# A change to a kernel

A Trainium2 kernel in raw Bass. Each change is traced through the code before it is run; then its result is given, and at the end why.

## The inputs

From the reference program:

~~~python
D_MODEL = 1024
BATCH = 1
SEQ = 512
DEPTH = 1
DEC_BATCH = 8
DEC_SEQ = 1
PAST_LEN = 1024
PAGE_SIZE = 128
N_META = 16
N_HEADS = 8
HEAD_DIM = 64
ATTN_WIDTH = N_HEADS * HEAD_DIM
N_IDX_HEADS = 8
IDX_DIM = 64
TOPK_MAX = 256
N_BUCKETS = 32
MAX_DISTANCE = 128
POOL_WINDOWS = (2, 4, 8, 16)
POOL_GROUPS = 4
POOL_WIDTH = D_MODEL // 2
POOL_GROUP_DIM = POOL_WIDTH // POOL_GROUPS
POOL_STATE = 15
N_EXPERTS = 32
TOP_EXPERTS = 4
D_EXPERT = D_MODEL
SWIGLU_LIMIT = 7.0
SWIGLU_ALPHA = 1.702
MOE_BLOCK = 64
Q_BLOCK = 128
EPS = 1e-6
SEG_WIDTHS = (ATTN_WIDTH, ATTN_WIDTH, ATTN_WIDTH, N_IDX_HEADS * IDX_DIM, IDX_DIM, N_IDX_HEADS, POOL_WIDTH, D_MODEL, D_MODEL)
IN_WIDTH = sum(SEG_WIDTHS)
kernel_name = 'dsa_pool_moe_hybrid_step'
_drawn_inputs = setup_inputs
def setup_inputs(seed: int = 0) -> dict:
    key = jax.random.key(seed)
    ks = jax.random.split(key, 24)
    f32 = jnp.float32
    n_pages = PAST_LEN // PAGE_SIZE
    n_used = DEC_BATCH * n_pages
    n_pool = n_used + n_used // 4
    def nrm(k, shape, scale):
        return jax.random.normal(k, shape, f32) * scale
    return {
        'x_prompt': nrm(ks[0], (BATCH, SEQ, D_MODEL), 1.0),
        'x_sample': nrm(ks[1], (DEC_BATCH, DEC_SEQ, D_MODEL), 1.0),
        'cache_k': nrm(ks[2], (DEPTH, n_pool, PAGE_SIZE, N_HEADS, HEAD_DIM), 1.0),
        'cache_v': nrm(ks[3], (DEPTH, n_pool, PAGE_SIZE, N_HEADS, HEAD_DIM), 1.0),
        'cache_kidx': nrm(ks[4], (DEPTH, n_pool, PAGE_SIZE, IDX_DIM), 1.0),
        'state_pool': nrm(ks[5], (DEPTH, DEC_BATCH, POOL_STATE, POOL_WIDTH), 1.0),
        'page_table': jax.random.permutation(ks[6], n_pool)[:n_used].reshape(DEC_BATCH, n_pages).astype(jnp.int32),
        'meta_tokens': nrm(ks[7], (N_META, D_MODEL), 1.0),
        'rel_bias': nrm(ks[8], (N_BUCKETS, N_HEADS), 0.5),
        'g_mix': 1.0 + nrm(ks[9], (DEPTH, D_MODEL), 0.05),
        'w_in': nrm(ks[10], (DEPTH, D_MODEL, IN_WIDTH), D_MODEL ** -0.5),
        'w_pool_mix': nrm(ks[11], (DEPTH, POOL_GROUPS, POOL_GROUP_DIM, POOL_GROUP_DIM), POOL_GROUP_DIM ** -0.5),
        'pool_scale': 1.0 + nrm(ks[12], (DEPTH, POOL_WIDTH), 0.05),
        'w_br_attn': nrm(ks[13], (DEPTH, ATTN_WIDTH, D_MODEL), ATTN_WIDTH ** -0.5),
        'w_br_pool': nrm(ks[14], (DEPTH, POOL_WIDTH, D_MODEL), POOL_WIDTH ** -0.5),
        'w_out': nrm(ks[15], (DEPTH, D_MODEL, D_MODEL), D_MODEL ** -0.5),
        'g_ffn': 1.0 + nrm(ks[16], (DEPTH, D_MODEL), 0.05),
        'w_router': nrm(ks[17], (DEPTH, D_MODEL, N_EXPERTS), D_MODEL ** -0.5),
        'b_router': nrm(ks[18], (DEPTH, N_EXPERTS), 0.01),
        'w_gate_up': nrm(ks[19], (DEPTH, N_EXPERTS, D_MODEL, 2 * D_EXPERT), D_MODEL ** -0.5),
        'b_gate_up': nrm(ks[20], (DEPTH, N_EXPERTS, 2 * D_EXPERT), 0.01),
        'w_down': nrm(ks[21], (DEPTH, N_EXPERTS, D_EXPERT, D_MODEL), D_EXPERT ** -0.5),
        'b_down': nrm(ks[22], (DEPTH, N_EXPERTS, D_MODEL), 0.01),
        'g_final': 1.0 + nrm(ks[23], (D_MODEL,), 0.05),
    }
def setup_inputs(seed=0):
    import zlib
    import numpy as np
    out = dict(_drawn_inputs(seed))
    spreads = {}
    factors = {'b_gate_up': 8.0, 'b_down': 8.0}
    for name, (base, spread) in spreads.items():
        noise = np.random.default_rng([zlib.crc32(name.encode()), seed]).standard_normal(out[name].shape)
        drawn = base * np.exp(spread * noise) if base else spread * noise
        out[name] = jnp.asarray(drawn.astype(out[name].dtype))
    for name, factor in factors.items():
        out[name] = (out[name] * factor).astype(out[name].dtype)
    return out
~~~

## The kernel

This version passes the check below. Parts that the changes do not touch are left out, as marked.

~~~python
from contextlib import ExitStack
import concourse.bass as bass
import numpy as np
from concourse import mybir
F32 = mybir.dt.float32
BF16 = mybir.dt.bfloat16
I32 = mybir.dt.int32
U32 = mybir.dt.uint32
ALU = mybir.AluOpType
ACT = mybir.ActivationFunctionType
AX = mybir.AxisListType
POOL = mybir.EngineType.Pool
SP = mybir.EngineType.SP
P = 128
D = 1024
KD = D // P
META, SEQ, NS = 16, 512, 8
NP_ = META + SEQ
NT = NP_ + NS
HALF = NT // 2
NTILE = 5
# ... lines 22 to 31 left out
NE, TOPE = 32, 4
CAP = 96
SLOTS = 128
GRP = 32
PASSES = -(-NT // CAP)
SELS = NE + 1
ROUNDS = 3
SEG = 512
# ... lines 40 to 53 left out
def build_step(nc, xT, xnat, consts, g_mix, w_mt, w_wi, w_v, w_mix, pool_scale, w_bra, w_brp, w_out,
# ... lines 55 to 58 left out
    with ctx:
        def sb(name, shape, dt=F32):
            return ctx.enter_context(nc.sbuf_tensor(name, shape, dt))
        def sem(name):
            return ctx.enter_context(nc.semaphore(name))
        def dram(name, shape, dt=F32):
            return nc.dram_tensor(name, shape, dt).ap()
# ... lines 66 to 72 stand in the diff
        KI = sb("region_ki", [P, NT])
        WR = sb("region_w", [P, 4 * 1024])
        cst = sb("cst", [P, C_W])
        ones = sb("ones", [P, P])
# ... lines 77 to 86 left out
        idx_i = [sb(f"idx_i{n}", [P, 1], I32) for n in range(2)]
        cnt_i = sb("cnt_i", [1, 8], I32)
        pt_sb = sb("pt_sb", [1, NS * NPAGE], I32)
        choices = sb("choices", [P, NTILE * SELS * 3])
# ... lines 91 to 97 stand in the diff
            v = region[:, at:at + n]
            names = "abcd"[:len(shape)]
            if len(shape) == 1:
                return v
            return v.rearrange(f"p ({' '.join(names)}) -> p {' '.join(names)}", **dict(zip(names[1:], shape[1:])))
        def slot(n):
            return n * RING
# ... lines 105 to 108 left out
        tokid = cst[:, C_TOK:C_TOK + NTILE]
        trash = cst[:, C_TRASH:C_TRASH + 1]
# ... lines 111 to 123 left out
        attnT = part(X1, 0, 4, NT)
        kiT = KI[:, :]
        vN = part(VN, 0, NTILE, AW)
        wring = part(WR, 0, 4, 1024)
# ... lines 128 to 135 stand in the diff
        wi_sb = part(W6, slot(2) + 3824, KD, H)
        vexp = part(W6, slot(2) + 2208, 2, AW)
        pt = [part(W6, slot(2) + 512 * n, 512) for n in range(4)]
        causal0 = part(W6, slot(2) + 2048, P)
# ... lines 140 to 158 left out
        wo = [part(W6, slot(n), KD, 512) for n in range(2)]
        def xn(t):
            return part(QK, D * t, D) if t < 4 else part(VN, 0, D)
# ... lines 162 to 169 stand in the diff
        rt_log = part(WR, 2048, NTILE, NE)
        rt_eq = part(WR, 2208, NTILE, TOPE, NE)
        rt_eg = part(WR, 2848, NTILE, TOPE, NE)
        rt_m = part(WR, 3488, NTILE, NE)
        rt_g = part(WR, 3648, NTILE, NE)
        rt_e = part(WR, 3808, NTILE, 8)
# ... lines 176 to 189 stand in the diff
        up_t = [part(XR, 2176 + 4 * SEG * n + SEG, SEG) for n in range(2)]
        sg_t = [part(XR, 2176 + 4 * SEG * n + 2 * SEG, SEG) for n in range(2)]
        act_t = [part(XR, 2176 + 4 * SEG * n + 3 * SEG, SEG) for n in range(2)]
        yf = part(W6, 0, NTILE, D)
# ... lines 194 to 209 left out
        gcol = [small(206 + n) for n in range(2)]
        spare = small(208)
        unused = [small(209 + n) for n in range(2)]
        top_v = part(WR, 3936, NTILE, 8)
        top_i = part(WR, 3976, NTILE, 8).bitcast(U32)
        PS = ctx.enter_context(nc.psum_tensor("PS", [P, 8, 512], F32))
        PSF = PS[:, :, :].rearrange("p a b -> p (a b)")
        def bank(n, w=512, at=0):
            return PSF[:, 512 * n + at:512 * n + at + w]
# ... lines 219 to 221 left out
        PTB = [bank(2), bank(3)]
        L_g = [bank(4, 256), bank(5, 256)]
        L_n = [bank(6, 1)[0:32], bank(7, 1)[0:32]]
# ... lines 225 to 239 stand in the diff
        kv_full = [sem(f"kv_full{n}") for n in range(2)]
        r_full = [sem(f"ring_full{n}") for n in range(6)]
        gath = [sem(f"gathered{n}") for n in range(2)]
# ... lines 243 to 258 left out
        def link(eng, ins, name, count):
            count[0] += 1
            ins.then_inc(S[name], 1)
            eng.wait_ge(S[name], count[0])
        block = ctx.enter_context(nc.Block())
        @block.sync
        def _(sp):
            def item(n):
                if n >= 4:
                    sp.wait_ge(S["proj_done"], job_of(n - 4) + 1)
# ... lines 269 to 276 left out
            def pages(n):
                if n >= 2:
                    sp.wait_ge(S["kvu"], n - 1)
# ... lines 280 to 282 left out
                for j, page in enumerate(found):
                    sp.dma_start(kv[n % 2][:, j, :], cache[bass.ds(page, 1)].rearrange("a p x -> (a p) x")).then_inc(kv_full[n % 2], 16)
# ... lines 285 to 287 left out
            sp.dma_start(gmix_sb, g_mix).then_inc(S["gmix_in"], 16)
            sp.dma_start(pt_sb[:, :], page_table).then_inc(S["small_in"], 16)
            sp.dma_start(psc_sb, pool_scale).then_inc(S["small_in"], 16)
            sp.dma_start(wi_sb, w_wi).then_inc(S["small_in"], 16)
# ... lines 292 to 306 stand in the diff
            sp.dma_start(strip, bias_strip).then_inc(S["strip_in"], 16)
            sp.wait_ge(S["dots_ready"], len(DOTS))
            sp.wait_ge(S["zi_set"], 16 * 16)
            sp.dma_start(o_state, state[:, 1:, :]).then_inc(S["out_done"], 16)
# ... lines 311 to 317 stand in the diff
            sp.wait_ge(S["dots_ready"], len(DOTS) + 1)
            sp.dma_start(bias_sb, bias_s).then_inc(S["bias_in"], 16)
# ... lines 320 to 324 left out
            sp.dma_start(o_kT, kT).then_inc(S["out_done"], 16)
            sp.dma_start(o_kiT, kiT[0:64, :]).then_inc(S["out_done"], 16)
            sp.wait_ge(S["pool_done"], PG)
            sp.dma_start(o_v[0:4 * P].rearrange("(t p) x -> p t x", p=P), vN[:, 0:4, :]).then_inc(S["out_done"], 16)
            sp.dma_start(o_v[4 * P:NT], vN[0:TAIL, 4, :]).then_inc(S["vtail_out"], 16)
            sp.wait_ge(S["vtail_out"], 16)
            for b in range(NS):
                sp.dma_start(vexp[8 * (b % 4):8 * (b % 4) + 8, b // 4, :], o_v[NP_ + b].partition_broadcast(8)).then_inc(S["vnew_in"], 16)
# ... lines 333 to 337 left out
            def ring_load(c, e):
                if c < 4:
                    src = w_gu[bass.ds(e, 1), c].rearrange("a p x -> (a p) x")
                else:
# ... lines 342 to 348 stand in the diff
            sp.wait_ge(S["ao_taken"], NTILE)
            for n in range(N_MT + 4 + 3 * KD, ITEMS):
                item(n)
            for t in range(NTILE):
                sp.dma_start(xn(t)[0:TROWS[t]], xnat[t * P:t * P + TROWS[t]]).then_inc(S["xn_in"], 16)
            for c in range(2, 6):
                ring_load(c, 0)
            sp.wait_ge(S["proj_done"], J_A + KD)
            sp.dma_start(gffn, g_ffn.partition_broadcast(P)).then_inc(S["late_in"], 16)
            sp.dma_start(gfin, g_final.partition_broadcast(P)).then_inc(S["late_in"], 16)
            sp.dma_start(rt_br, b_router.partition_broadcast(P)).then_inc(S["late_in"], 16)
            for t in range(NTILE):
                sp.wait_ge(S["dve_taken"], KD + t + 1)
                sp.dma_start(y_acc[t * P:t * P + TROWS[t]], xn(t)[0:TROWS[t]]).then_inc(S["acc_init"], 16)
                sp.wait_ge(S["hf_done"], t + 1)
                sp.dma_start(h_rows[t * P:t * P + TROWS[t]], hf(t)[0:TROWS[t]]).then_inc(S["acc_init"], 16)
            for c in range(2):
                ring_load(c, 0)
# ... lines 367 to 373 stand in the diff
                    sp.wait_ge(S["round_done"], (b * NE + e - 1) * ROUNDS + 1)
                    ring_load(0, e)
                    sp.wait_ge(S["round_done"], (b * NE + e - 1) * ROUNDS + 2)
# ... lines 377 to 384 stand in the diff
            experts(0, 1)
            sp.wait_ge(S["cnt_ready"], 1)
            most = sp.value_load(cnt_i[0:1, 0:1], min_val=0, max_val=NT)
# ... lines 388 to 393 left out
            for t in range(NTILE):
                sp.wait_ge(S["fin_y"], t + 1)
                sp.dma_start(o_y[t * P:t * P + TROWS[t]], yf[0:TROWS[t], t, :]).then_inc(S["out_done"], 16)
            sp.wait_ge(S["out_done"], 16 * (4 + NTILE))
        @block.gpsimd
        def _(po):
            n = [0]
            po.wait_ge(S["cst_in"], 16)
            po.memset(ones[:, :], 1.0).then_inc(S["ones_set"], 1)
            po.memset(eps_t, EPS).then_inc(S["eps_set"], 1)
            po.wait_ge(S["ones_set"], 1)
# ... lines 405 to 407 left out
            for b in range(NS):
                _, found = nc.values_load_multi_w_load_instructions(pt_sb[0:1, NPAGE * b:NPAGE * b + NPAGE], [POOL], min_val=0, max_val=NPOOL - 1)
                for g, page in enumerate(found):
                    lo = 64 * (b % 2)
                    po.dma_start(kidx[lo:lo + 64, b // 2, g * PAGE:g * PAGE + PAGE], cache_kiT[bass.ds(page, 1)].rearrange("a p x -> (a p) x"))\
                        .then_inc(S["kidx_in"], 16)
# ... lines 414 to 422 left out
                po.tensor_copy(kidx[64 * r:64 * r + 64, :, PAST], kiT[64 * r:64 * r + 64, NP_ + r:NT:2]).then_inc(S["kinew_set"], 1)
# ... lines 424 to 429 left out
            po.tensor_scalar(wblk[0:64], wsel, wcol[0:64], None, ALU.mult).then_inc(S["wblk_done"], 1)
# ... lines 431 to 443 left out
            for g in range(PG):
# ... lines 445 to 454 left out
                link(po, po.tensor_tensor(sd, pT[:, g, PAD + NP_:PAD + NT], st[:, :, 14], ALU.add), "po_step", n)
                for k in range(2, w):
                    link(po, po.tensor_tensor(sd, sd, st[:, :, 15 - k], ALU.add), "po_step", n)
                link(po, po.tensor_tensor(src[:, PAD:2 * PAD], src[:, PAD:2 * PAD], rcnt[:, g, :], ALU.mult), "po_step", n)
                link(po, po.tensor_scalar(src[:, 2 * PAD:], src[:, 2 * PAD:], 1.0 / w, None, ALU.mult), "po_step", n)
                po.dma_start(o_pT[:, g, :], pT[:, g, PAD + NP_ - 15:PAD + NT]).then_inc(S["ztmp_in"], 16)
                po.wait_ge(S["ztmp_in"], 16 * (g + 1))
                po.tensor_tensor(pT[:, g, PAD:], src[:, PAD:], pT[:, g, PAD:], ALU.subtract).then_inc(S["pool_done"], 1)
                po.wait_ge(S["pool_done"], g + 1)
# ... lines 464 to 468 left out
            po.wait_ge(S["qz_done"], 1)
            po.memset(qT[0:64], 0.0).then_inc(S["qz_zero"], 1)
            po.wait_ge(S["qz_zero"], 1)
            for d in range(KD):
                po.wait_ge(S["act_taken"], J_GATE + 3 * d + 2)
                po.tensor_tensor(sbb[:, d, :], sbb[:, d, :], btmp, ALU.mult).then_inc(S["b_mult"], 1)
                po.wait_ge(S["b_mult"], d + 1)
# ... lines 476 to 480 left out
            for i, (t, h) in enumerate(HEADS):
                if i == 1:
                    po.wait_ge(S["attn_s_done"], 2)
                if h == 0 and t:
                    po.wait_ge(S["mask_done"], t)
                if i >= 2:
                    po.wait_ge(S["lgp_done"], i - 1)
                r, w = ROWS[t], KEYS[t]
                m = causal0 if t == 0 else score[:, SCORE_AT[t]:SCORE_AT[t] + w]
                po.tensor_tensor(mb[i % 2][0:r, 0:w], m[0:r], strip[0:r, h, 512 - P * t:512 - P * t + w], ALU.add)\
                    .then_inc(S["mb_done"], 1)
                po.wait_ge(S["mb_done"], i + 1)
            po.wait_ge(S["m_done"], KD)
            link(po, po.memset(zrow[0:CAP], 0.0), "po_step", n)
            for a in range(2):
                po.dma_start(y_acc[NT:NT + CAP, 512 * a:512 * a + 512], zrow[0:CAP]).then_inc(scat[a], 16)
                po.wait_ge(scat[a], 16)
# ... lines 498 to 510 stand in the diff
                with po.Fori(0, NE // 2) as i:
                    for u in range(2):
# ... lines 513 to 519 left out
                        po.sem_inc(S["pool_may"], 1)
                        po.indirect_dma_start(y_acc, bass.IndirectOffsetOnAxis(ap=idx_i[u][0:CAP, :], axis=0),
                                              ysc[u][0:CAP], None, compute_op=ALU.add).then_inc(scat[u], 16)
# ... lines 523 to 532 left out
        def _(act):
            def take(j, dst, src, func=ACT.Copy, scale=1.0):
                act.wait_ge(S["proj_done"], j + 1)
# ... lines 536 to 545 left out
            act.wait_ge(S["proj_done"], 1)
# ... lines 547 to 654 left out
            def experts(b):
                hTe_out(b * SELS + 1)
                with act.Fori(0, NE // 2) as i:
                    for u in range(2):
                        e = i * 2 + u
                        ne = b * NE + e
# ... lines 661 to 690 left out
        def _(pe):
# ... lines 692 to 913 left out
            def hf_turn(t):
                r = TROWS[t]
                if t:
                    pe.wait_ge(S["hfT_taken"], t)
                pe.wait_ge(S["hf_done"], t + 1)
                for k in range(KD):
                    mm = pe.transpose(PSF[:, 3072 + r * k:3072 + r * k + r], hf(t)[0:r, P * k:P * k + P], ident[0:r, 0:r])
                mm.then_inc(S["hfT_ready"], 1)
            def route(t):
                r = TROWS[t]
                pe.wait_ge(S["hfT_taken"], t + 1)
                if t >= 2:
                    pe.wait_ge(S["log_taken"], t - 1)
                for k in range(KD):
                    mm = pe.matmul(bank(4 + t % 2, NE)[0:r], hfT[t % 2][:, k, 0:r], wr_sb[:, k, :], start=(k == 0), stop=(k == KD - 1))
                mm.then_inc(S["router_ready"], 1)
            for t in range(NTILE):
# ... lines 931 to 935 left out
                mm.then_inc(S["proj_done"], 1)
# ... lines 937 to 943 left out
            pe.wait_ge(S["m_ready"], 1)
            pe.matmul(bank(6, NE * NTILE), tri, rt_m.rearrange("p t e -> p (t e)"), start=True, stop=False)
            pe.matmul(bank(6, NE * NTILE), ones[:, :], rt_before[:, 0:NTILE, :].rearrange("p t e -> p (t e)"), start=False, stop=True)
            pe.matmul(bank(6, NE, NE * NTILE), ones[:, :], rt_before[:, NTILE, :], start=True, stop=True).then_inc(S["rank_ready"], 1)
            pe.wait_ge(S["gtr_ready"], 1)
            for t in range(4):
                pe.transpose(bank(7, P, P * t)[0:NE], rt_g[:, t, :], ident)
            pe.wait_ge(S["log_taken"], NTILE)
            pe.transpose(bank(5, P)[0:NE], rt_g[:, 4, :], ident).then_inc(S["gtr_ready"], 1)
# ... lines 953 to 959 stand in the diff
                pe.wait_ge(gath[u], half * 16)
                for k in range(KD):
                    mm = pe.transpose(bank(5 + k // 4, CAP, CAP * (k % 4)), xg[u][0:CAP, P * k:P * k + P], ident[0:CAP, 0:CAP])
                mm.then_inc(S["xt_ready"], 1)
            def weights(c):
# ... lines 965 to 975 stand in the diff
                    for j, (q, g) in enumerate(((0, 0), (0, 1), (0, 2), (1, 2))):
                        pe.matmul(bank(3)[GRP * j:GRP * j + GRP], actT[:, k, GRP * g:GRP * g + GRP], w_dn[:, k, 512 * q:512 * q + 512],
                                  start=(k == 0), stop=(k == KD - 1))
            def down_rest(ks):
                for k in ks:
                    for j, (q, g) in enumerate(((2, 0), (2, 1), (3, 0), (3, 1))):
                        mm = pe.matmul(bank(4, 256)[GRP * j:GRP * j + GRP], actT[:, k, GRP * g:GRP * g + GRP], w_dn[:, k, 256 * q:256 * q + 256],
                                       start=(k == 0), stop=(k == KD - 1))
                mm.then_inc(S["down_done"], 1)
            def experts(b):
# ... lines 986 to 999 stand in the diff
                        pe.wait_ge(r_full[2], (ne + 1) * 16)
                        pe.wait_ge(r_full[3], (ne + 1) * 16)
                        gu_round(bank(1), ((2, 0), (2, 1), (2, 2), (3, 2)))
                        gu_round(bank(2), ((1, 0), (1, 1), (3, 0), (3, 1)))
                        pe.wait_ge(S["act_full"], ne * 2 + 1)
# ... lines 1005 to 1011 left out
                        pe.wait_ge(S["actT_ready"], ne * 2 + 1)
                        pe.wait_ge(S["y_ready"], ne + 1)
                        pe.wait_ge(r_full[4], (ne + 1) * 16)
                        down_wide(range(4))
                        pe.wait_ge(S["act_full"], ne * 2 + 2)
# ... lines 1017 to 1020 left out
                        pe.wait_ge(S["actT_ready"], ne * 2 + 2)
                        pe.wait_ge(r_full[5], (ne + 1) * 16)
# ... lines 1023 to 1031 left out
            pe.wait_ge(S["bd_in"], 16)
            pe.wait_ge(S["gT_done"], 1)
            for t in range(NTILE):
# ... lines 1035 to 1038 left out
                mm.then_inc(S["gb_ready"], 1)
        @block.vector
        def _(dve):
            n = [0]
            L = lambda ins: link(dve, ins, "dve_step", n)
            dve.memset(pT[:, :, 0:PAD], 0.0)
            dve.memset(pool_a[:, 0:PAD], 0.0)
# ... lines 1046 to 1057 stand in the diff
            for k in range(KD):
                dve.scalar_tensor_tensor(out=hT[:, k, :], in0=x_in[:, k, :], scalar=gmix_sb[:, k:k + 1], in1=KI[:, :],
                                         op0=ALU.mult, op1=ALU.mult).then_inc(S["h_done"], 1)
            dve.wait_ge(S["act_taken"], J_WI + 1)
            for i, (t, h) in enumerate(DOTS):
                dve.wait_ge(S["relu_done"], i + 1)
# ... lines 1064 to 1066 left out
                if h == 0:
                    dve.tensor_scalar(sc, rl, wi_nat[0:r, t, h:h + 1], None, ALU.mult).then_inc(S["acc_done"], 1)
                else:
                    dve.wait_ge(S["acc_done"], i)
                    dve.scalar_tensor_tensor(out=sc, in0=rl, scalar=wi_nat[0:r, t, h:h + 1], in1=sc,
                                             op0=ALU.mult, op1=ALU.add).then_inc(S["acc_done"], 1)
            dve.wait_ge(S["dots_ready"], len(DOTS) + 2)
            dve.tensor_copy(score_s[0:NS], PSF[0:NS, 4 * 512:4 * 512 + KEYS_S]).then_inc(S["sidx_taken"], 1)
            dve.wait_ge(S["sidx_taken"], 1)
# ... lines 1076 to 1080 left out
            dve.tensor_scalar(score_s[0:NS], score_s[0:NS], (NONCAUSAL + TAKEN) / 2, OUT, ALU.is_gt, ALU.mult).then_inc(S["smask_done"], 1)
            dve.wait_ge(S["Lqk_done"], 1)
            dve.wait_ge(S["slot5_set"], 1)
            dve.wait_ge(S["bias_in"], 16)
# ... lines 1085 to 1088 left out
            dve.tensor_reduce(mx2, lg_s, AX.X, ALU.max).then_inc(S["lgs_done"], 1)
            dve.wait_ge(S["mxT_ready"], 1)
            L(dve.tensor_reduce(mq, bank(7, P)[0:2].rearrange("g (j x) -> g x j", j=4), AX.X, ALU.max))
            dve.tensor_scalar(mq4.rearrange("g (j x) -> g j x", j=4), mq.unsqueeze(1).broadcast_to([2, 4, 32]), -1.0, None, ALU.mult)\
                .then_inc(S["mq_done"], 1)
            dve.wait_ge(S["mb_ready"], 1)
            dve.tensor_copy(nmx2, bank(7, 2, P)).then_inc(S["nmax_s"], 1)
# ... lines 1096 to 1100 left out
                dve.tensor_scalar(sc, sc, (NONCAUSAL + TAKEN) / 2, OUT, ALU.is_gt, ALU.mult).then_inc(S["mask_done"], 1)
# ... lines 1102 to 1105 left out
                dve.tensor_scalar(lg_s[:, g, :], lg_s[:, g, :], rs2[:, g:g + 1], None, ALU.mult).then_inc(S["ps_norm"], 1)
# ... lines 1107 to 1130 left out
                dve.tensor_scalar(p, p, rsum[0:ROWS[t], i:i + 1], None, ALU.mult).then_inc(S["p_norm"], 1)
            for i, (t, h) in enumerate(HEADS):
# ... lines 1133 to 1135 left out
                if i >= 4:
                    dve.wait_ge(S["pt_ready"], i - 3)
                dve.tensor_tensor_reduce(lg[i % 4][0:r, 0:w], SB_[i % 2][0:r, 0:w], mb[i % 2][0:r, 0:w], -1.0, 3.0e38,
                                         ALU.add, ALU.min, nmax[0:r, i:i + 1]).then_inc(S["lgp_done"], 1)
# ... lines 1140 to 1142 left out
            dve.wait_ge(S["b_mult"], KD)
            for d in range(KD):
                j = J_A + d
                dve.wait_ge(S["proj_done"], j + 1)
                m = sga[:, d, :].rearrange("p (a b) -> p a b", a=2)
                dve.tensor_tensor(m, PB[j % 2][:, :, 0:HALF], m, ALU.mult).then_inc(S["dve_taken"], 1)
                dve.wait_ge(S["dve_taken"], d + 1)
                dve.tensor_tensor(sga[:, d, :], sga[:, d, :], sbb[:, d, :], ALU.add).then_inc(S["m_done"], 1)
            def norm_rows(t):
                r = TROWS[t]
                dve.wait_ge(S["row_ms"], 2 * t + 2)
                L(dve.reciprocal(rms[0:r, t:t + 1], rms[0:r, t:t + 1]))
                dve.scalar_tensor_tensor(out=hf(t)[0:r], in0=xn(t)[0:r], scalar=rms[0:r, t:t + 1], in1=gffn[0:r],
                                         op0=ALU.mult, op1=ALU.mult).then_inc(S["hf_done"], 1)
            def find(t):
                r = TROWS[t]
                dve.wait_ge(S["router_ready"], t + 1)
                dve.tensor_tensor(rt_log[0:r, t, :], bank(4 + t % 2, NE)[0:r], rt_br[0:r], ALU.add).then_inc(S["log_taken"], 1)
                dve.wait_ge(S["log_taken"], t + 1)
                L(dve.max(out=top_v[:, t, :], in_=rt_log[:, t, :]))
                L(dve.max_index(out=top_i[:, t, :], in_max=top_v[:, t, :], in_values=rt_log[:, t, :]))
            dve.wait_ge(S["xn_in"], 16 * NTILE)
            for t in range(NTILE):
                j, r = J_WO + t, TROWS[t]
                dve.wait_ge(S["proj_done"], j + 1)
                x1 = xn(t)[0:r].rearrange("p (a b) -> p a b", a=2)
                dve.tensor_tensor(x1, PB[j % 2][0:r], x1, ALU.add).then_inc(S["dve_taken"], 1)
                if t == 0:
                    dve.wait_ge(S["late_in"], 48)
# ... lines 1172 to 1179 stand in the diff
            find(NTILE - 2)
            find(NTILE - 1)
            L(dve.tensor_copy(rt_e, top_i[:, :, :]))
            dve.tensor_tensor(rt_w, top_v[:, :, 0:TOPE], top_v[:, :, 0:1].broadcast_to([P, NTILE, TOPE]), ALU.subtract).then_inc(S["sel_ready"], 1)
# ... lines 1184 to 1188 left out
            for t in range(NTILE):
                ins = dve.tensor_tensor(rt_before[:, t + 1, :], rt_before[:, t, :], rt_m[:, t, :], ALU.add)
                if t < NTILE - 1:
                    L(ins)
            ins.then_inc(S["m_ready"], 1)
            dve.wait_ge(S["sel_ready"], 2)
            L(dve.tensor_reduce(sum4, rt_w, AX.X, ALU.add))
            L(dve.reciprocal(sum4, sum4))
            L(dve.tensor_tensor(rt_w, rt_w, sum4.unsqueeze(2).broadcast_to([P, NTILE, TOPE]), ALU.mult))
# ... lines 1198 to 1204 stand in the diff
                                       op0=ALU.add, op1=ALU.mult))
            L(dve.tensor_scalar(posv[:, :, 0:NE], rt_eg[:, :, 0, :], -1.0, None, ALU.add))
            L(dve.tensor_reduce(rt_cnt[0:1, 0:1], bank(6, NE, NE * NTILE)[0:1], AX.X, ALU.max))
# ... lines 1208 to 1210 left out
            dve.sem_inc(S["cnt_ready"], 1)
            dve.wait_ge(S["gtr_ready"], 2)
            dve.wait_ge(S["hfT_ready"], NTILE)
# ... lines 1214 to 1231 stand in the diff
                with dve.Fori(0, NE // 2) as i:
# ... lines 1233 to 1263 stand in the diff
            experts(0)
            with dve.Fori(1, PASSES) as b:
                with dve.If(b * CAP < most):
                    dve.tensor_scalar(iota_b, iota_b, float(CAP), None, ALU.add).then_inc(S["slots_moved"], 1)
                    dve.wait_ge(S["slots_moved"], b)
                    experts(b)
            def fin_row(t):
# ... lines 1271 to 1273 left out
                dve.scalar_tensor_tensor(out=yf[0:r, t, :], in0=yf[0:r, t, :], scalar=rms2[0:r, t:t + 1], in1=gfin[0:r],
                                         op0=ALU.mult, op1=ALU.mult).then_inc(S["fin_y"], 1)
            for t in range(NTILE):
                r = TROWS[t]
                dve.wait_ge(yf_full[t], 16)
                dve.wait_ge(S["gb_ready"], t + 1)
                y2 = yf[0:r, t, :].rearrange("p (a b) -> p a b", a=2)
                dve.tensor_tensor(y2, PB[t % 2][0:r], y2, ALU.add).then_inc(S["fin_gb"], 1)
# ... lines 1282 to 1308 left out
def kernel(**inputs):
# ... lines 1310 to 1318 left out
    w_mt = np.concatenate([tiles(qi), tiles(np.concatenate([ki, ki], axis=1)), tiles(k), tiles(q), tiles(p), gates])
    def rows4(w):
        return w.reshape(4, P, KD, P).transpose(2, 1, 0, 3).reshape(KD, P, 512)
# ... lines 1322 to 1327 stand in the diff
        "consts": constants(),
        "g_mix": x["g_mix"][0].reshape(KD, P).T,
        "w_mt": w_mt.reshape(-1, P, KD * P),
# ... lines 1331 to 1333 left out
        "pool_scale": x["pool_scale"][0].reshape(PG, P).T,
        "w_bra": rows4(x["w_br_attn"][0]),
        "w_brp": rows4(x["w_br_pool"][0]),
# ... lines 1337 to 1343 stand in the diff
        "g_ffn": x["g_ffn"][0],
        "g_final": x["g_final"],
# ... lines 1346 to 1375 left out
~~~

## The check

Each version is built for the chip and then run in the instruction-level simulator with its race detector on. The run must end, and the outputs must be finite and agree with the reference within bounds. A version can fail by a data race, a semaphore race, a deadlock, NaN or inf, wrong values, a read of memory that it has not written, or a refusal by the build. The simulator fills memory that was never written with NaN and refuses most reads of bytes that still belong to an earlier tile. The race detector takes semaphore waits and drains, with what follows from them, as order. Queue order serves between TensorE's matmuls and transposes, except in the row-tile case below; on another engine it does not order a compute instruction's write after an earlier compute instruction's read, whatever the distance. It also counts as data races, when nothing orders them, two engines on one PSUM bank and 32-partition quadrant, reads included; two matmuls from different row tiles of one tiling mode into one bank and quadrant; and two Pool instructions in which different Q7 cores both read or both write the same 16 partitions, the cores being counted from each operand's start partition. A wait on an engine's compute instruction covers its earlier compute instructions. Most reads of SBUF or PSUM bytes last written under another tensor's name are refused, padding included.

## Change 1, to the kernel above

~~~diff
--- before.py
+++ after.py
@@ -66,7 +66,6 @@
         y_acc = dram("y_acc", (NT + CAP, D))
         h_rows = dram("h_rows", (NT + CAP, D))
         wi_row = dram("wi_row", (NS, H))
-        b_terms = dram("b_terms", (3, NE, 2 * D), BF16)
         W6 = sb("weight_ring", [P, 6 * RING])
         X1 = sb("region_x1", [P, KD * NT])
         X2 = sb("region_x2", [P, KD * NT])
@@ -91,7 +90,7 @@
         with ExitStack() as early:
             HR, QK, QI, VN = [early.enter_context(nc.sbuf_tensor(name, [P, n], F32)) for name, n in
                               (("region_h", KD * NT), ("region_qk", 8 * NT), ("region_qi", 4 * NT), ("region_v", NTILE * AW))]
-        XR = sb("region_experts", [P, 2176 + 9 * SEG])
+        XR = sb("region_experts", [P, 2176 + 14 * SEG])
         actT = sb("act_turned", [P, KD, CAP])
         def part(region, at, *shape):
             n = int(np.prod(shape))
@@ -128,8 +127,6 @@
         w_v_sb = part(W6, slot(5), KD, AW)
         kv = [part(W6, slot(n), NPAGE, AW) for n in range(2)]
         pT = part(W6, slot(2), PG, PAD + NT)
-        b_nat = part(W6, slot(1), SEG)
-        b_cut = [part(W6, slot(1) + SEG + SEG // 2 * n, SEG // 2).bitcast(BF16) for n in range(3)]
         pool_a = part(W6, slot(2) + 2208, PAD + NT)
         pool_b = part(W6, slot(2) + 2760, PAD + NT)
         mix_sb = part(W6, slot(2) + 3312, PG, P)
@@ -162,8 +159,6 @@
         def hf(t):
             return part(X2, D * t, D) if t < 4 else part(VN, D, D)
         zrow = part(VN, 2 * D, 512)
-        b_rows = part(VN, 0, D).bitcast(BF16)
-        pick3 = part(VN, 2 * D, GRP // 2).bitcast(BF16)
         hfT = [part(QI, n * 1024, KD, P) for n in range(2)]
         gffn = part(WR, 0, D)
         gfin = part(WR, D, D)
@@ -176,14 +171,16 @@
         rt_w = part(WR, 3848, NTILE, TOPE)
         rt_br = part(WR, 3872, NE)
         rt_cnt = part(WR, 3904, NE)
-        rt_before = part(XR, 0, NTILE + 1, NE)
+        rt_before = part(XR, 1024, NTILE + 1, NE)
         posv = part(X1, 4 * D, NTILE, SELS)
-        gx = part(choices, 0, NTILE, SELS, 3)
+        gx = choices[:, :].bitcast(BF16).rearrange("p (t e x) -> p t e x", t=NTILE, e=SELS)
         gT = part(X2, 700, NTILE, P)
         bd_sb = part(X2, 1340, D)
         xg = [part(X1, D * n, D) for n in range(2)]
         ysc = [part(X1, D * (2 + n), D) for n in range(2)]
-        cmpm = [part(XR, NTILE * SLOTS * n, NTILE, SLOTS) for n in range(2)]
+        cmpm = [part(XR, NTILE * SLOTS // 2 * n, NTILE * SLOTS // 2).bitcast(BF16).rearrange("p (t s) -> p t s", t=NTILE) for n in range(2)]
+        b_rows = part(XR, 2176 + 8 * SEG, ROUNDS * SEG)
+        b_wide = part(XR, 2176 + 11 * SEG, ROUNDS, SEG)
         hTe = part(XR, 1280, KD, CAP)
         iota_b = part(XR, 2048, SLOTS)
         gate_t = [part(XR, 2176 + 4 * SEG * n, SEG) for n in range(2)]
@@ -225,15 +222,15 @@
         O_g = [bank(5), bank(6)]
         AO = [bank(4), bank(5)]
         names = """Lqk_done acc_done acc_init actT_ready act_full act_taken all_added ao_taken as_ready
-        attn_s_done b_kept b_mult b_rows_in b_split bd_in bgu_in bias_in causal_done clamp_done cmp_ready
+        attn_s_done b_mult b_rows_in b_wide_done bd_in bias_in biased causal_done clamp_done cmp_ready
         cnt_ready cst_in dots_ready down_done dve_step dve_taken eps_set exp_done exps_done fin_gb fin_rs
-        fin_sq fin_y gT_done gated gb_ready gmix_in gtr_ready hTe_ready h_done hfT_ready hfT_taken hf_done
-        idx_ready kidx_in kinew_set kvu late_in lgp_done lgs_done log_taken m_done m_ready mask_done mb_done
-        mb_ready mq_done mxT_ready nmax_s og_ready om_done ones_set out_done p_norm po_step pool_done pool_may
-        pool_pad proj_done psT_ready ps_norm pt_ready pt_taken ptz_done pv_pair qi_zero qz_done qz_zero
-        rank_ready relu_done round_done router_ready row_ms rows_zero s_ready sel_ready sidx_taken sig_done
+        fin_sq fin_y gT_done gated gb_ready gcol_set gmix_in gtr_ready hTe_ready h_done hfT_ready hfT_taken
+        hf_done idx_ready kidx_in kinew_set kvu late_in lgp_done lgs_done log_taken m_done m_ready mask_done
+        mb_done mb_ready mq_done mxT_ready nmax_s og_ready om_done ones_set out_done p_norm po_step pool_done
+        pool_may pool_pad proj_done psT_ready ps_norm pt_ready pt_taken ptz_done pv_pair qi_zero qz_done
+        qz_zero rank_ready relu_done round_done router_ready row_ms s_ready sel_ready sidx_taken sig_done
         slot5_set slot_ready slots_moved small_in smask_done sq_done stT_in strip_in sums_ready turned
-        unused_done up_done vnew_in vtail_out wblk_done wcol_in wi_out wo0_in wo1_in wv_in xn_in xt_ready
+        unused_done up_full vnew_in vtail_out wblk_done wcol_in wi_out wo0_in wo1_in wv_in xn_in xt_ready
         y_ready zero_rows zi_set zq_done zq_zero ztmp_in""".split()
         S = {n: sem(n) for n in names}
         w_full = [sem(f"w_full{n}") for n in range(4)]
@@ -292,15 +289,11 @@
             sp.dma_start(mix_sb, w_mix).then_inc(S["small_in"], 16)
             sp.dma_start(wr_sb[:, :, :], w_router).then_inc(S["small_in"], 16)
             sp.dma_start(bias_new, bias_n).then_inc(S["small_in"], 16)
-            sp.dma_start(b_nat, b_gu).then_inc(S["bgu_in"], 16)
             for n in range(4):
                 item(n)
             sp.wait_ge(S["small_in"], 96)
             sp.wait_ge(S["h_done"], KD)
             sp.dma_start(stT, stateT).then_inc(S["stT_in"], 16)
-            sp.wait_ge(S["b_split"], 3)
-            for n in range(3):
-                sp.dma_start(b_terms[n].rearrange("e (c x) -> (e c) x", x=SEG), b_cut[n]).then_inc(S["b_kept"], 16)
             sp.dma_start(w_v_sb, w_v).then_inc(S["wv_in"], 16)
             for n in range(4, 9):
                 item(n)
@@ -311,7 +304,6 @@
             for n in range(9, 12):
                 item(n)
             pages(0)
-            sp.wait_ge(S["b_kept"], 48)
             pages(1)
             for n in range(12, N_MT):
                 item(n)
@@ -342,7 +334,7 @@
                     src = w_down[bass.ds(e, 1), c - 4].rearrange("a p x -> (a p) x")
                 sp.dma_start(W6[:, slot(c):slot(c + 1)], src).then_inc(r_full[c], 16)
             def bias_load(e):
-                sp.dma_start(b_rows[0:3, :], b_terms[:, bass.ds(e, 1), :].rearrange("t a x -> t (a x)")).then_inc(S["b_rows_in"], 16)
+                sp.dma_start(b_rows[0:P:GRP, :], b_gu[bass.ds(e, 1)].rearrange("a j x -> (a j) x")).then_inc(S["b_rows_in"], 16)
             sp.wait_ge(S["kvu"], 2 * NS)
             sp.dma_start(wo[0], w_out[0]).then_inc(S["wo0_in"], 16)
             sp.dma_start(wo[1], w_out[1]).then_inc(S["wo1_in"], 16)
@@ -367,7 +359,7 @@
             sp.wait_ge(S["acc_init"], 16 * 2 * NTILE)
             sp.wait_ge(S["hfT_ready"], NTILE)
             sp.dma_start(bd_sb[0:NE], b_down).then_inc(S["bd_in"], 16)
-            sp.wait_ge(S["rows_zero"], 1)
+            sp.wait_ge(S["gT_done"], 1)
             bias_load(0)
             def experts(b, first):
                 with sp.Fori(first, NE) as e:
@@ -377,8 +369,9 @@
                     ring_load(2, e)
                     sp.wait_ge(S["round_done"], (b * NE + e - 1) * ROUNDS + 3)
                     ring_load(1, e)
+                    ring_load(3, e)
+                    sp.wait_ge(S["b_wide_done"], b * NE + e)
                     bias_load(e)
-                    ring_load(3, e)
                     for c in range(2):
                         sp.wait_ge(S["down_done"], (b * NE + e - 1) * 2 + c + 1)
                         ring_load(4 + c, e)
@@ -498,13 +491,11 @@
                 po.dma_start(h_rows[NT:NT + CAP, 512 * a:512 * a + 512], zrow[0:CAP]).then_inc(S["zero_rows"], 16)
             po.wait_ge(S["zero_rows"], 32)
             po.wait_ge(S["acc_init"], 16 * 2 * NTILE)
-            po.memset(b_rows, 0.0).then_inc(S["rows_zero"], 1)
-            link(po, po.memset(pick3, 0.0), "po_step", n)
-            po.memset(pick3[0:3], 1.0).then_inc(S["rows_zero"], 1)
             def gather(b, e, u):
                 po.wait_ge(S["idx_ready"], b * SELS + e + 1)
                 po.sem_inc(S["pool_may"], 1)
-                po.indirect_dma_start(xg[u][0:CAP], None, h_rows, bass.IndirectOffsetOnAxis(ap=idx_i[u][0:CAP, :], axis=0))\
+                po.indirect_dma_start(xg[u][0:CAP], None, h_rows, bass.IndirectOffsetOnAxis(ap=idx_i[u][0:CAP, :], axis=0),
+                                      bounds_check=NT - 1, oob_is_err=False)\
                     .then_inc(gath[u], 16)
             def experts(b):
                 gather(b, 0, 0)
@@ -953,7 +944,7 @@
             def pick(n, e, u):
                 pe.wait_ge(S["cmp_ready"], n)
                 for t in range(NTILE):
-                    mm = pe.matmul(bank(6, 3, 400 + 8 * u), cmpm[u][:, t, :], gx[:, t, bass.ds(e, 1), :].rearrange("p a x -> p (a x)"),
+                    mm = pe.matmul(bank(6, 6, 400 + 8 * u), cmpm[u][:, t, :], gx[:, t, bass.ds(e, 1), :].rearrange("p a x -> p (a x)"),
                                    start=(t == 0), stop=(t == NTILE - 1))
                 mm.then_inc(S["slot_ready"], 1)
             def turn_rows(n, half, u):
@@ -965,11 +956,9 @@
                 return W6[:, slot(c):slot(c + 1)].rearrange("p (k x) -> p k x", k=KD)
             w_dn = W6[:, slot(4):slot(6)].rearrange("p (k x) -> p k x", k=KD)
             def gu_round(out, units):
-                for j, (c, g) in enumerate(units):
-                    pe.matmul(out[GRP * j:GRP * j + GRP], pick3[:, :], b_rows[:, SEG * c:SEG * c + SEG], start=True, stop=False)
                 for k in range(KD):
                     for j, (c, g) in enumerate(units):
-                        mm = pe.matmul(out[GRP * j:GRP * j + GRP], hTe[:, k, GRP * g:GRP * g + GRP], weights(c)[:, k, :], start=False, stop=(k == KD - 1))
+                        mm = pe.matmul(out[GRP * j:GRP * j + GRP], hTe[:, k, GRP * g:GRP * g + GRP], weights(c)[:, k, :], start=(k == 0), stop=(k == KD - 1))
                 mm.then_inc(S["round_done"], 1)
             def down_wide(ks):
                 for k in ks:
@@ -986,14 +975,12 @@
                 pick(b * SELS + 1, 0, 0)
                 turn_rows(b * SELS + 1, b * (NE // 2 + 1) + 1, 0)
                 pe.wait_ge(S["gT_done"], 1)
-                pe.wait_ge(S["rows_zero"], 2)
                 with pe.Fori(0, NE // 2) as i:
                     for u in range(2):
                         e = i * 2 + u
                         ne = b * NE + e
                         pe.wait_ge(r_full[0], (ne + 1) * 16)
                         pe.wait_ge(r_full[1], (ne + 1) * 16)
-                        pe.wait_ge(S["b_rows_in"], (ne + 1) * 16)
                         pe.wait_ge(S["hTe_ready"], b * SELS + e + 1)
                         gu_round(bank(0), ((0, 0), (0, 1), (0, 2), (1, 2)))
                         pick(b * SELS + e + 2, e + 1, 1 - u)
@@ -1046,12 +1033,6 @@
             dve.memset(pool_b[:, 0:PAD], 0.0).then_inc(S["pool_pad"], 1)
             for hp in range(2):
                 dve.memset(qi_v[hp][64 - 64 * hp:128 - 64 * hp], 0.0).then_inc(S["qi_zero"], 1)
-            dve.wait_ge(S["bgu_in"], 16)
-            dve.tensor_copy(b_cut[0], b_nat).then_inc(S["b_split"], 1)
-            for n_ in range(2):
-                dve.wait_ge(S["b_split"], n_ + 1)
-                L(dve.tensor_tensor(b_nat, b_nat, b_cut[n_], ALU.subtract))
-                dve.tensor_copy(b_cut[n_ + 1], b_nat).then_inc(S["b_split"], 1)
             dve.wait_ge(S["act_taken"], 1)
             L(dve.reciprocal(KI[:, :], KI[:, :]))
             dve.wait_ge(S["gmix_in"], 16)
@@ -1172,8 +1153,10 @@
                     L(dve.memset(rt_log, 0.0))
                     L(dve.memset(posv, -1.0))
                     L(dve.memset(gx, 0.0))
-                    L(dve.tensor_copy(gx[:, :, 0:NE, 0], tokid.unsqueeze(2).broadcast_to([P, NTILE, NE])))
-                    L(dve.memset(gx[:, :, 0:NE, 1], 1.0))
+                    L(dve.tensor_copy(gx[:, :, 0:NE, 0], tokid[:, 0:1].unsqueeze(2).broadcast_to([P, NTILE, NE])))
+                    for t_ in range(1, NTILE):
+                        L(dve.memset(gx[:, t_, 0:NE, 1], float(t_)))
+                    L(dve.memset(gx[:, :, 0:NE, 2], 1.0))
                 norm_rows(t)
                 if t >= 2:
                     find(t - 2)
@@ -1198,7 +1181,10 @@
             L(dve.tensor_tensor(rt_eg, rt_eq, rt_w.unsqueeze(3).broadcast_to([P, NTILE, TOPE, NE]), ALU.mult))
             dve.tensor_reduce(rt_g, rt_eg.rearrange("p t k e -> p t e k"), AX.X, ALU.add).then_inc(S["gtr_ready"], 1)
             dve.wait_ge(S["gtr_ready"], 1)
-            L(dve.tensor_copy(gx[:, :, 0:NE, 2], rt_g))
+            L(dve.tensor_copy(gx[:, :, 0:NE, 3], rt_g))
+            L(dve.tensor_tensor(rt_eg[:, :, 1, :], rt_g, gx[:, :, 0:NE, 3], ALU.subtract))
+            L(dve.tensor_copy(gx[:, :, 0:NE, 4], rt_eg[:, :, 1, :]))
+            L(dve.tensor_tensor(gx[:, :, 0:NE, 5], rt_eg[:, :, 1, :], gx[:, :, 0:NE, 4], ALU.subtract))
             dve.wait_ge(S["m_ready"], 1)
             dve.wait_ge(S["rank_ready"], 1)
             L(dve.scalar_tensor_tensor(out=rt_eg[:, :, 0, :], in0=bank(6, NTILE * NE).rearrange("p (t e) -> p t e", t=NTILE), scalar=1.0, in1=rt_m,
@@ -1214,18 +1200,22 @@
             dve.wait_ge(S["acc_init"], 16 * 2 * NTILE)
             L(dve.tensor_copy(gT[0:NE, 0:4, :], bank(7)[0:NE].rearrange("p (t x) -> p t x", t=4)))
             L(dve.tensor_copy(gT[0:NE, 4, :], bank(5, P)[0:NE]))
+            L(dve.memset(b_rows, 0.0))
             dve.memset(act_t[1][64:P], 0.0).then_inc(S["gT_done"], 1)
             def compare(e, u):
                 dve.tensor_tensor(cmpm[u], iota_b.unsqueeze(1).broadcast_to([P, NTILE, SLOTS]),
                                   posv[:, :, bass.ds(e, 1)].broadcast_to([P, NTILE, SLOTS]), ALU.is_equal).then_inc(S["cmp_ready"], 1)
             def index(nsel, u):
                 dve.wait_ge(S["slot_ready"], nsel)
-                sl = bank(6, 3, 400 + 8 * u)
-                dve.scalar_tensor_tensor(out=unused[u][0:CAP], in0=trash[0:CAP], scalar=sl[0:CAP, 1:2], in1=trash[0:CAP], op0=ALU.mult, op1=ALU.subtract)\
+                sl = bank(6, 6, 400 + 8 * u)
+                dve.scalar_tensor_tensor(out=unused[u][0:CAP], in0=trash[0:CAP], scalar=sl[0:CAP, 2:3], in1=trash[0:CAP], op0=ALU.mult, op1=ALU.subtract)\
                     .then_inc(S["unused_done"], 1)
-                dve.wait_ge(S["unused_done"], nsel)
-                dve.tensor_tensor(idx_i[u][0:CAP, :], sl[0:CAP, 0:1], unused[u][0:CAP], ALU.subtract)
-                dve.tensor_copy(gcol[u], sl[:, 2:3]).then_inc(S["idx_ready"], 1)
+                dve.tensor_reduce(gcol[u], sl[:, 3:6], AX.X, ALU.add).then_inc(S["gcol_set"], 1)
+                dve.wait_ge(S["unused_done"], 2 * nsel - 1)
+                dve.scalar_tensor_tensor(out=unused[u][0:CAP], in0=sl[0:CAP, 1:2], scalar=-float(P), in1=unused[u][0:CAP], op0=ALU.mult, op1=ALU.add)\
+                    .then_inc(S["unused_done"], 1)
+                dve.wait_ge(S["unused_done"], 2 * nsel)
+                dve.tensor_tensor(idx_i[u][0:CAP, :], sl[0:CAP, 0:1], unused[u][0:CAP], ALU.subtract).then_inc(S["idx_ready"], 1)
             def experts(b):
                 compare(0, 0)
                 index(b * SELS + 1, 0)
@@ -1233,31 +1223,43 @@
                     for u in range(2):
                         e = i * 2 + u
                         ne = b * NE + e
+                        dve.wait_ge(S["b_rows_in"], (ne + 1) * 16)
                         compare(e + 1, 1 - u)
+                        dve.stream_shuffle(b_wide.rearrange("p r x -> p (r x)"), b_rows, [0] * GRP).then_inc(S["b_wide_done"], 1)
+                        dve.wait_ge(S["b_wide_done"], ne + 1)
                         dve.wait_ge(S["round_done"], ne * ROUNDS + 1)
-                        dve.tensor_scalar(gate_t[0], bank(0), 7.0, None, ALU.min).then_inc(S["clamp_done"], 1)
+                        dve.tensor_tensor(gate_t[0], bank(0), b_wide[:, 0, :], ALU.add).then_inc(S["biased"], 1)
+                        dve.wait_ge(S["biased"], ne * 4 + 1)
+                        dve.tensor_scalar(gate_t[0], gate_t[0], 7.0, None, ALU.min).then_inc(S["clamp_done"], 1)
                         if u == 0:
                             dve.wait_ge(scat[1], (b * (NE // 2) + i + 1) * 16)
                         else:
                             dve.wait_ge(scat[0], (b * (NE // 2) + i + 2) * 16)
                         index(b * SELS + e + 2, 1 - u)
+                        dve.wait_ge(S["gcol_set"], b * SELS + e + 1)
                         dve.wait_ge(S["sig_done"], ne * 2 + 1)
                         dve.scalar_tensor_tensor(out=gate_t[0], in0=gate_t[0], scalar=gcol[u], in1=sg_t[0], op0=ALU.mult, op1=ALU.mult)\
                             .then_inc(S["gated"], 1)
                         dve.wait_ge(S["round_done"], ne * ROUNDS + 2)
-                        dve.tensor_scalar(up_t[0], bank(1), 7.0, -7.0, ALU.min, ALU.max).then_inc(S["up_done"], 1)
+                        dve.tensor_tensor(up_t[0], bank(1), b_wide[:, 1, :], ALU.add).then_inc(S["biased"], 1)
+                        dve.wait_ge(S["biased"], ne * 4 + 2)
+                        dve.tensor_scalar(up_t[0], up_t[0], 7.0, -7.0, ALU.min, ALU.max).then_inc(S["up_full"], 1)
                         dve.wait_ge(S["gated"], ne * 2 + 1)
-                        dve.wait_ge(S["up_done"], ne * 2 + 1)
+                        dve.wait_ge(S["up_full"], ne * 2 + 1)
                         dve.scalar_tensor_tensor(out=act_t[0], in0=up_t[0], scalar=1.0, in1=gate_t[0], op0=ALU.add, op1=ALU.mult)\
                             .then_inc(S["act_full"], 1)
                         dve.wait_ge(S["round_done"], ne * ROUNDS + 3)
-                        dve.tensor_scalar(gate_t[1][0:64], bank(2)[0:64], 7.0, None, ALU.min).then_inc(S["clamp_done"], 1)
-                        dve.tensor_scalar(up_t[1][0:64], bank(2)[64:P], 7.0, -7.0, ALU.min, ALU.max).then_inc(S["up_done"], 1)
+                        dve.tensor_tensor(gate_t[1][0:64], bank(2)[0:64], b_wide[0:64, 2, :], ALU.add).then_inc(S["biased"], 1)
+                        dve.wait_ge(S["biased"], ne * 4 + 3)
+                        dve.tensor_scalar(gate_t[1][0:64], gate_t[1][0:64], 7.0, None, ALU.min).then_inc(S["clamp_done"], 1)
+                        dve.tensor_tensor(up_t[1][0:64], bank(2)[64:P], b_wide[64:P, 2, :], ALU.add).then_inc(S["biased"], 1)
+                        dve.wait_ge(S["biased"], ne * 4 + 4)
+                        dve.tensor_scalar(up_t[1][0:64], up_t[1][0:64], 7.0, -7.0, ALU.min, ALU.max).then_inc(S["up_full"], 1)
                         dve.wait_ge(S["sig_done"], ne * 2 + 2)
                         dve.scalar_tensor_tensor(out=gate_t[1][0:64], in0=gate_t[1][0:64], scalar=gcol[u][0:64], in1=sg_t[1][0:64],
                                                  op0=ALU.mult, op1=ALU.mult).then_inc(S["gated"], 1)
                         dve.wait_ge(S["gated"], ne * 2 + 2)
-                        dve.wait_ge(S["up_done"], ne * 2 + 2)
+                        dve.wait_ge(S["up_full"], ne * 2 + 2)
                         dve.scalar_tensor_tensor(out=act_t[1][0:64], in0=up_t[1][0:64], scalar=1.0, in1=gate_t[1][0:64],
                                                  op0=ALU.add, op1=ALU.mult).then_inc(S["act_full"], 1)
             most = dve.value_load(cnt_i[0:1, 0:1], min_val=0, max_val=NT)
@@ -1322,6 +1324,7 @@
     i = np.arange(P)
     strip = x["rel_bias"][buckets(512 + i[:, None] - np.arange(STRIP)[None, :])].transpose(0, 2, 1)
     dist = PAST - (256 * (i[:, None] // 32) + np.arange(256)[None, :])
+    bgu = x["b_gate_up"][0].reshape(NE, 4, SEG)
     arrays = {
         "xT": rows.T.reshape(KD, P, NT).transpose(1, 0, 2),
         "xnat": rows,
@@ -1337,7 +1340,7 @@
         "w_out": x["w_out"][0].reshape(KD, P, 2, 512).transpose(2, 1, 0, 3),
         "w_router": x["w_router"][0].reshape(KD, P, NE).transpose(1, 0, 2),
         "b_router": x["b_router"][0],
-        "b_gu": x["b_gate_up"][0].reshape(P, SEG),
+        "b_gu": bgu[:, ((0, 2, 1), (0, 2, 1), (0, 2, 3), (1, 3, 3))].reshape(NE, 4, ROUNDS * SEG),
         "w_gu": x["w_gate_up"][0].reshape(NE, KD, P, 4, SEG).transpose(0, 3, 2, 1, 4).reshape(NE, 4, P, RING),
         "w_down": x["w_down"][0].reshape(NE, 2, 4, P, D).transpose(0, 1, 3, 2, 4).reshape(NE, 2, P, RING),
         "b_down": x["b_down"][0],
~~~

### Trace

1. The diff, in order.
   - `b_terms` (DRAM) goes.
   - `XR` grows from 6784 to 9344 floats per partition.
   - `b_nat`, `b_cut` (W6 slot 1) and the VN views `b_rows`, `pick3` go.
   - `rt_before` moves to XR 1024, `gx` becomes bf16 with 6 fields, `cmpm` becomes bf16, and `b_rows`, `b_wide` enter XR.
   - Semaphores: `b_wide_done`, `biased`, `gcol_set`, `up_full` enter; `b_kept`, `b_split`, `bgu_in`, `rows_zero`, `up_done` leave.
   - SP loses the bias split and the `b_kept` wait; `bias_load` has a new source and a new wait.
   - Pool loses memsets and gains `bounds_check` on the gather.
   - PE: `pick` is 6 wide, and `gu_round` loses its bias matmul.
   - DVE: gx fields, `index`, shuffle, bias adds.
   - Host: `b_gu` is reordered.

2. Space. `early` closes before `XR` is made, so XR lies within the bytes of HR (4288), QK (4288), QI (2144) and VN (2560), 13280 floats together. XR plus actT is 9344 + 768 = 10112, so the peak does not rise. The overlay changes: `b_rows` at XR 6272..7808 is QK 1984..3520, which holds xn(1) to xn(3). `b_wide` at 7808..9344 is QK 3520..4288 and QI 0..768. actT is now QI 768..1536. The `hfT` views lie in QI 0..2048.

3. Does `memset(b_rows)` overwrite xn while it is read? Its readers are DVE's in-place add into `x1`, the DMA to `y_acc`, `norm_rows`, and the producers of `row_ms`. DVE waits `acc_init` 160 before the memset, `row_ms` 2t+2 in `norm_rows`, and later L links cover its own reads. That closes.

4. Does `b_wide` or actT overwrite hfT under PE? The last routes read hfT[1] (t=3) and hfT[0] (t=4), and post `router_ready` 4 and 5. `find(4)` on DVE waits 5, and all expert work follows. actT is filled from PE transposes that follow the routes on PE, after `act_full`. PE order, joined with the wait on DVE, closes this, and nothing reads hfT afterwards.

5. The XR small views. `cmpm` occupies 0..320 and 320..640, `rt_before` 1024..1216, `hTe` 1280..2048. They are disjoint. `rt_before` lies in HR, whose late use is the merge feeding the output projection; DVE has passed `proj_done` for all J_WO tiles before it runs. Its initial memset is in an omitted line that uses the same view.

6. `gx` shape: `choices` has 5·33·3 = 495 floats, 990 bf16, and 5·33·6 = 990. All of it is zeroed first. Field 0 is `tokid[:, 0:1]`, broadcast from [P,1,1] to [P,5,32]; if it holds the partition number, at most 127, bf16 is exact. Field 1 is t from 1 to 4 and 0 for tile 0. Field 2 is 1. Fields 3 to 5 split the gate: g, the rest in `rt_eg[:, :, 1, :]`, and the rest of that, about 24 bits. The scratch is free, since DVE waited `gtr_ready` 1 after the reduce that read it. Both `pick` operands are bf16, and the sum goes to fp32 PSUM.

7. `index`. Count 1: unused = 0, then −128·t, and idx = p + 128t. Count 0: unused = −trash, and idx = trash. `unused_done` for nsel=1 goes to 1, 2; for nsel=2 to 3, 4; for nsel=34 (b=1, first) to 67, 68. The waits `2 * nsel - 1` and `2 * nsel` match. `idx_ready` now follows the idx write that Pool needs. `gcol_set` is one per call; expert e waits b·33+e+1, which is its own call. Rewriting `gcol[1-u]` follows the previous expert's reads, which the `gated` ne·2+2 wait covers.

8. Does PE `pick` hit bank 6 while DVE reads? Columns 400..405 and 408..413 do not overlap. Pick n waits `cmp_ready` n; that compare stands on DVE after all of index n−1, and its completion covers earlier instructions. The bank is then quiet. Rewriting `cmpm[u]` follows the `slot_ready` n−2 that DVE waited for.

9. The gather with `bounds_check=NT-1`. Trash rows are skipped, so unused rows of `xg` keep old bytes. Could those be unwritten? `xg` is X1 columns 0..2047; `attnT` covers X1 0..2143 under the same tensor name, so the first trip finds written, finite attention values, and later trips earlier rows. These rows have gcol = 0, so act is 0 times a finite value, and they scatter to trash rows. The limit is taken as the last legal index; token 535 needs that. The Trainium skill does not say how the check is counted.

10. Bias load. `b_rows[0:P:GRP, :]` has 4 rows at partitions 0, 32, 64, 96 with 1536 floats; the source `b_gu[e]` is (4,1536). Is the partition step legal? The Trainium skill's SBUF page binds compute operands to a step of one row; its DMA page says the partition comes from dim 0, where this step is. The memset posts before `gT_done`, which SP waits for, so every shuffled partition is written and the DMA follows it.

11. Host order. Column 0 of the table is (0,0,0,1), column 1 (2,2,2,3), column 2 (1,1,3,3). The PE units give chunks 0,0,0,1; 2,2,2,3; 1,1,3,3. The shuffle mask of 32 zeros copies row 0 of each quadrant. These agree.

12. Bias counts. ne=0: `b_rows_in` 16, shuffle, `b_wide_done` 1. SP e=1 waits `b_wide_done` 1 and then reloads. ne=15 and ne=31 wait 256 and 512, and SP waits 15 and 31 before those loads. At b=1, e=0, SP waits 32, which is reached. One bias DMA is in flight at a time. Is there a cycle? Bias ne needs only rounds of ne−1 and its shuffle, and SP puts it before the `down_done` waits; down ne−1 uses rings 4 and 5 loaded one trip earlier. No cycle.

13. Bias adds. Each has one PSUM input and one SBUF input. `up_t[1]` reads both at partition 64 and writes from 0. `biased` rises four per expert and is waited before each in-place clamp: 1..4 at ne=0, 125..128 at ne=31. `clamp_done` keeps two per expert, posted after the clamp. The next shuffle follows the wait for the last `b_wide` read.

14. `gu_round`: `start=(k == 0)` clears bank × one quadrant per unit, 32 rows each, so units stay apart. PE returns to banks 0 to 2 only after `act_full`, which follows the bank reads.

15. Removed split. The SP `b_split` wait came after `h_done`, and h_done instructions follow the removed DVE lines, so no other order leaves with it. `pages(1)` waited only for the reads of `b_cut`, which are gone.

16. No step ends in a failure. The riskiest new access is the shuffle of `b_rows` into `b_wide` over old QK and QI bytes; `b_rows_in`, `b_wide_done` and `router_ready` order it. The strided partition slice and the bounds check leave some doubt. The forecast is a pass.

Verdict before the run: it passes the check (chance of passing: 75 in 100).

### Result

The version passed the check.

## Why change 1 passed

A near version failed with a data race:

~~~text
PsumBankConflict: PSUM bank conflict (core 0): PE WRITE(PS) and the earlier DVE READ(PS) both use PSUM bank 6, partitions 0-31, and nothing orders them: the earlier instruction is DVE instruction #515 and engine PE is only synchronized with DVE instructions through #514.
Prior Instruction I-8375 : DVE TensorReduce out=[dt.float32@smalls_set+206:[[212, 128], [1, 1]]] in=[dt.float32@PS_set+3475:[[4096, 128], [1, 3]]] op=AluOpType.add axis=AxisListType.X  update:S[gcol_set]++1
[cut]
~~~

From that version to this one:

~~~diff
--- before.py
+++ after.py
@@ -1211,4 +1211,5 @@
                 dve.scalar_tensor_tensor(out=unused[u][0:CAP], in0=trash[0:CAP], scalar=sl[0:CAP, 2:3], in1=trash[0:CAP], op0=ALU.mult, op1=ALU.subtract)\
                     .then_inc(S["unused_done"], 1)
+                dve.tensor_reduce(gcol[u], sl[:, 3:6], AX.X, ALU.add).then_inc(S["gcol_set"], 1)
                 dve.wait_ge(S["unused_done"], 2 * nsel - 1)
                 dve.scalar_tensor_tensor(out=unused[u][0:CAP], in0=sl[0:CAP, 1:2], scalar=-float(P), in1=unused[u][0:CAP], op0=ALU.mult, op1=ALU.add)\
@@ -1216,5 +1217,4 @@
                 dve.wait_ge(S["unused_done"], 2 * nsel)
                 dve.tensor_tensor(idx_i[u][0:CAP, :], sl[0:CAP, 0:1], unused[u][0:CAP], ALU.subtract).then_inc(S["idx_ready"], 1)
-                dve.tensor_reduce(gcol[u], sl[:, 3:6], AX.X, ALU.add).then_inc(S["gcol_set"], 1)
             def experts(b):
                 compare(0, 0)
~~~

The riskiest place is the end of `index`. PE may touch bank 6 again once it has seen `idx_ready` directly or through a chain, and a wait on an engine's compute instruction covers that one and the earlier compute instructions on that engine, not later ones. In the passing version the last instruction of `index` is `dve.tensor_tensor(idx_i[u][0:CAP, :], sl[0:CAP, 0:1], ...)`, which reads bank 6 and itself posts `idx_ready`. The `tensor_reduce` over `sl[:, 3:6]` stands earlier, so the `idx_ready` wait covers it too.

In the near version that reduce came after the `idx_ready` post. The message names it: DVE instruction #515, a `TensorReduce` over three PSUM columns at element 3475. Bank 6 starts at 3072, so that is column 403, field 3 of the u=0 slot. PE was synchronized through #514, the instruction just before it on DVE, which in the printed order is the `idx_i` write that posts `idx_ready`; its write to bank 6, partitions 0-31, was unordered with the read. The chain is likely Pool's gather, `gath`, then PE; the part of the message shown names neither the PE instruction nor the semaphore that PE had waited for. Different columns do not help, because the check, like the Trainium skill's PSUM page, counts bank and quadrant.

The trace in hindsight. Step 8 came nearest: pick n waits `cmp_ready` n, and that compare follows index n−1 on DVE. That closes `pick` against index reads, but "The bank is then quiet" speaks of picks only; other PE writes to bank 6 were not examined. `turn_rows` as printed writes `bank(5 + k // 4, ...)`, banks 5 and 6, after `gath`, which is ordered after `idx_ready`. The trace missed this path, and step 7 noted only that `idx_ready` follows the idx write, not that the bank 6 reduce precedes it. Step 16 called the shuffle the riskiest new access, while the near version failed in `index`. Step 10's strided slice and step 9's bounds check are settled for the simulator; the chip was not run. Step 2 did not count omitted tensors, and step 5 leaned on an omitted `rt_before` line and on a guess about the merge.

To carry over. When reads of a PSUM bank are added before or after a semaphore post, check that every read precedes or is the instruction another engine's wait reaches, for all PE writers of that bank, transposes included.
